# A change to a kernel

A Trainium2 kernel in raw Bass. Each change is traced through the code before it is run; then its result is given, and at the end why.

## The inputs

From the reference program:

~~~python
D_MODEL = 1024
BATCH = 1
SEQ = 512
DEPTH = 2
GRID_W = 64
CTX_LEN = 256
N_MIXERS = 4
EPS = 1e-6
ROPE_BASE = 10000.0
FOURIER_GROUPS = 8
DIFF_HEADS = 8
DIFF_HEAD_DIM = 64
DIFF_Q_BLOCK = 128
SSD_D_INNER = 2 * D_MODEL
SSD_HEAD_DIM = 64
SSD_HEADS = SSD_D_INNER // SSD_HEAD_DIM
SSD_STATE = 128
SSD_GROUPS = 8
SSD_CONV = 5
SSD_CONV_DIM = SSD_D_INNER + 2 * SSD_GROUPS * SSD_STATE
SSD_IN_DIM = SSD_D_INNER + SSD_CONV_DIM + 2 * SSD_HEADS
HGRN_HEAD_DIM = 128
HGRN_HEADS = D_MODEL // HGRN_HEAD_DIM
SCAN_CHUNK = 64
PEER_HEADS = 8
PEER_N_KEYS = 128
PEER_EXPERTS = PEER_N_KEYS ** 2
PEER_KEY_DIM = 256
PEER_TOPK = 16
PEER_BLOCK = 128
kernel_name = "hybrid_prefix_dit_fnet_diffattn_ssd_hgrn2_peer"
_drawn_inputs = setup_inputs
def setup_inputs(seed: int = 0) -> dict:
    key = jax.random.key(seed)
    ks = iter(jax.random.split(key, 40))
    D = D_MODEL
    def nrm(shape, scale):
        return jax.random.normal(next(ks), shape, jnp.float32) * scale
    def n_of(kind):
        return len(range(kind, DEPTH, N_MIXERS))
    nA, nB, nC, nD = n_of(0), n_of(1), n_of(2), n_of(3)
    dt0 = jnp.exp(jax.random.uniform(next(ks), (nC, 2, SSD_HEADS), jnp.float32,
                                     math.log(1e-3), math.log(1e-1)))
    return {
        "x": nrm((BATCH, SEQ, D), 1.0),
        "c": nrm((BATCH, D), 1.0),
        "ctx": nrm((BATCH, CTX_LEN, D), 1.0),
        "c_ctx": nrm((D,), 1.0),
        "w_mod": nrm((DEPTH, D, 6 * D), 0.5 * D ** -0.5),
        "b_mod": nrm((DEPTH, 6 * D), 0.02),
        "norm_g": 1.0 + nrm((DEPTH, 2, D), 0.02),
        "four_w_out": nrm((nA, D, D), D ** -0.5),
        "diff_w_in": nrm((nB, D, 3 * D), D ** -0.5),
        "diff_lam": nrm((nB, 4, DIFF_HEAD_DIM), 0.1),
        "diff_norm_g": 1.0 + nrm((nB, 2 * DIFF_HEAD_DIM), 0.02),
        "diff_w_out": nrm((nB, D, D), D ** -0.5),
        "ssd_w_in": nrm((nC, D, SSD_IN_DIM), D ** -0.5),
        "ssd_conv_w": nrm((nC, SSD_CONV, SSD_CONV_DIM), SSD_CONV ** -0.5),
        "ssd_conv_b": nrm((nC, SSD_CONV_DIM), 0.02),
        "ssd_a_log": jnp.log(jax.random.uniform(next(ks), (nC, 2, SSD_HEADS), jnp.float32, 1.0, 16.0)),
        "ssd_dt_bias": dt0 + jnp.log(-jnp.expm1(-dt0)),
        "ssd_d": 1.0 + nrm((nC, SSD_HEADS), 0.1),
        "ssd_norm_g": 1.0 + nrm((nC, SSD_D_INNER), 0.02),
        "ssd_w_out": nrm((nC, SSD_D_INNER, D), SSD_D_INNER ** -0.5),
        "hgrn_w_in": nrm((nD, D, 5 * D), D ** -0.5),
        "hgrn_lb": nrm((DEPTH, D), 0.1),
        "hgrn_norm_g": 1.0 + nrm((nD, D), 0.02),
        "hgrn_w_out": nrm((nD, D, D), D ** -0.5),
        "peer_wq": nrm((DEPTH, D, PEER_HEADS * PEER_KEY_DIM), D ** -0.5),
        "peer_keys": nrm((DEPTH, PEER_HEADS, 2, PEER_N_KEYS, PEER_KEY_DIM // 2), (PEER_KEY_DIM // 2) ** -0.5),
        "peer_u": nrm((DEPTH, PEER_EXPERTS, D), D ** -0.5),
        "peer_v": nrm((DEPTH, PEER_EXPERTS, D), 0.25),
        "final_g": 1.0 + nrm((D,), 0.02),
    }
def setup_inputs(seed=0):
    import zlib
    import numpy as np
    out = dict(_drawn_inputs(seed))
    spreads = {}
    factors = {'norm_g': 5.468, 'diff_lam': 2.69, 'diff_norm_g': 24.586, 'final_g': 7.412}
    for name, (base, spread) in spreads.items():
        noise = np.random.default_rng([zlib.crc32(name.encode()), seed]).standard_normal(out[name].shape)
        drawn = base * np.exp(spread * noise) if base else spread * noise
        out[name] = __import__('jax').numpy.asarray(drawn.astype(out[name].dtype))
    for name, factor in factors.items():
        out[name] = (out[name] * factor).astype(out[name].dtype)
    return out
~~~

## The kernel

This version passes the check below. Parts that the changes do not touch are left out, as marked.

~~~python
import concourse.bass as bass
from concourse import mybir
P = 128
D = 1024
KD = D // P
SEQ, CTX = 512, 256
LT, CT = SEQ // P, CTX // P
NT = LT + CT
GRID_W = 64
GROUPS = 8
HEADS, HEAD_DIM = 8, 64
ROPE_BASE = 10000.0
# ... lines 13 to 23 left out
EARLY = 4
LATE = 12 - EARLY
X_AT = 0
MOD2_AT = 6144
MOD1_AT = 12288
H_AT = 18432
# ... lines 30 to 36 left out
BIAS_AT = 34536
# ... lines 38 to 40 left out
YT_AT = 34536
WOUT_AT = 40680
# ... lines 43 to 84 left out
def build(nc, x, cc, w_mod, b_mod, norm_g, four_w, diff_w_in, diff_lam, diff_g, diff_w_out, peer_wq,
# ... lines 86 to 91 left out
    def at(off, *shape):
        n = 1
        for s in shape:
            n *= s
        v = A[:, off:off + n]
        if len(shape) == 2:
            v = v.rearrange("p (a b) -> p a b", b=shape[1])
        if len(shape) == 3:
            v = v.rearrange("p (a b c) -> p a b c", b=shape[1], c=shape[2])
        return v
    def bank(b, n=512):
        return PS[:, b * 512:b * 512 + n]
# ... lines 104 to 118 left out
    def sem(name):
        if name not in sems:
            sems[name] = nc.alloc_semaphore(name)
        return sems[name]
    def wait(eng, name, value):
        if not (isinstance(value, int) and value <= 0):
            eng.wait_ge(sem(name), value)
    sel = at(SEL_AT, 2 * P)[0:2, :]
    def mod_row(base, kind, stream):
        return at(base + kind * 2 * D + stream * D, D)
    def square_sums(tiles, junk, signal):
# ... lines 130 to 132 left out
        nc.scalar.activation(rstd[:, 0:tiles], ssq[:, 0:tiles], ACT.Sqrt, scale=1.0 / D, bias=eps
                             ).then_inc(sem(signal), 1)
    def modulation(i):
        n = f"m{i}_"
        wm = w_mod[i].rearrange("(k p) n -> p k n", p=P)
        bias = at(BIAS_AT, 2 * D)
        gains = at(NORM_G_AT, D)
        def weights(ch):
            return at(WMOD_AT + 4096 * ch, KD, 512)
# ... lines 142 to 146 left out
        with nc.Block() as block:
            @block.sync
            def _(sp):
                if i == 0:
                    sp.dma_start(c_in, cc).then_inc(sem("c_in"), 16)
                for ch in range(EARLY):
                    sp.dma_start(weights(ch), wm[:, :, ch * 512:(ch + 1) * 512]).then_inc(sem(n + f"w{ch}"), 16)
                    if ch == 1:
                        sp.dma_start(bias[0:2, :], b_mod[i:i + 1, 0:2 * D].to_broadcast([2, 2 * D])
                                     ).then_inc(sem(n + "tables"), 16)
                        sp.dma_start(sel, ident_rows).then_inc(sem(n + "tables"), 16)
                        sp.dma_start(ident_sb, ident).then_inc(sem(n + "tables"), 16)
                        sp.dma_start(gains, norm_g[i:i + 1, 0, :].to_broadcast([P, D])).then_inc(sem(n + "gains"), 16)
                if i == 0:
                    xt = x.rearrange("(t p) d -> p t d", p=P)
                    sp.dma_start(X[:, 0:LT, :], xt[:, 0:LT, :]).then_inc(sem("x_in"), 16)
                    sp.dma_start(X[:, LT:, :], xt[:, LT:, :]).then_inc(sem("x_in"), 16)
                    sp.dma_start(at(DFT_L_AT, 4096), dft_l).then_inc(sem("dft_in"), 16)
                    sp.dma_start(at(DFT_G_AT, 256), dft_g).then_inc(sem("dft_in"), 16)
            @block.tensor
            def _(pe):
                pe.wait_ge(sem("silu"), 1)
                def product(ch):
                    pe.wait_ge(sem(n + f"w{ch}"), 16)
                    for k in range(KD):
                        last = nc.tensor.matmul(bank(ch // 2)[0:2, :], silu_c[:, k, :], weights(ch)[:, k, :],
                                                start=(k == 0), stop=(k == KD - 1))
                    last.then_inc(sem(n + "product"), 1)
                def spread(ch):
                    wait(pe, n + "spread_out", ch - 1)
                    for s in range(2):
                        o = bank(2 + 2 * (ch % 2) + s)
                        if ch % 2:
                            last = nc.tensor.matmul(o, ones, acc(ch, s), start=True, stop=True)
                        else:
                            last = nc.tensor.matmul(o, sel[:, s * P:(s + 1) * P], row(ch), start=True, stop=True)
                    last.then_inc(sem(n + "spread"), 1)
                for ch in range(0, EARLY, 2):
                    product(ch)
                    if ch == 0:
                        pe.wait_ge(sem(n + "tables"), 48)
                    pe.wait_ge(sem(n + "row"), ch // 2 + 1)
                    spread(ch)
                    pe.wait_ge(sem(n + "acc"), ch // 2 + 1)
                    spread(ch + 1)
            @block.vector
            def _(dve):
                if i == 0:
                    nc.vector.memset(eps, EPS).then_inc(sem("eps"), 1)
                nc.vector.memset(ones, 1.0)
                dve.wait_ge(sem("silu"), 1)
                for ch in range(0, EARLY, 2):
                    dve.wait_ge(sem(n + f"w{ch + 1}"), 16)
                    for k in range(KD):
                        for s in range(2):
                            a, c, w = acc(ch + 1, s), silu_c[:, k, s:s + 1], weights(ch + 1)[:, k, :]
                            if k == 0:
                                nc.vector.tensor_scalar(a, w, c, None, ALU.mult)
                            else:
                                nc.vector.scalar_tensor_tensor(out=a, in0=w, scalar=c, in1=a, op0=ALU.mult, op1=ALU.add)
                        dve.drain()
                        if k == KD // 2:
                            dve.wait_ge(sem(n + "tables"), 48)
                            dve.wait_ge(sem(n + "product"), ch // 2 + 1)
                            nc.vector.tensor_tensor(row(ch), bank(ch // 2)[0:2, :], bias[0:2, ch * 512:(ch + 1) * 512],
                                                    ALU.add).then_inc(sem(n + "row"), 1)
                    for s in range(2):
                        a = acc(ch + 1, s)[0:1, :]
                        last = nc.vector.tensor_tensor(a, a, bias[0:1, (ch + 1) * 512:(ch + 2) * 512], ALU.add)
                    last.then_inc(sem(n + "acc"), 1)
                dve.wait_ge(sem(n + "rms"), 1)
                nc.vector.reciprocal(rstd[:, 0:NT], rstd[:, 0:NT])
                dve.wait_ge(sem(n + "gains"), 16)
                for half in range(2):
                    dve.wait_ge(sem(n + "spread_out"), EARLY - 1 + half)
                    for s in range(2):
                        v = mod_row(MOD1_AT, 1, s)[:, half * 512:(half + 1) * 512]
                        nc.vector.scalar_tensor_tensor(out=v, in0=v, scalar=1.0, in1=gains[:, half * 512:(half + 1) * 512],
                                                       op0=ALU.add, op1=ALU.mult)
            @block.scalar
            def _(act):
                def spread_out(ch):
                    act.wait_ge(sem(n + "spread"), ch + 1)
                    for s in range(2):
                        last = nc.scalar.copy(at(MOD1_AT + ch // 2 * 2 * D + s * D + ch % 2 * 512, 512),
                                              bank(2 + 2 * (ch % 2) + s))
                    last.then_inc(sem(n + "spread_out"), 1)
                if i == 0:
                    act.wait_ge(sem("c_in"), 16)
                    nc.scalar.activation(silu_c.rearrange("p k s -> p (k s)"), c_in, ACT.Silu
                                         ).then_inc(sem("silu"), 1)
                    act.wait_ge(sem("eps"), 1)
                else:
                    square_sums(NT, at(H_AT, D), n + "rms")
                for ch in range(EARLY):
                    spread_out(ch)
                    if i == 0 and ch == 2:
                        act.wait_ge(sem("x_in"), 32)
                        square_sums(NT, at(H_AT, D), n + "rms")
    ident_rows = rope[1]
    rope_t = rope[0]
    def late_streams(i):
        return 2 if i == 0 else 1
    def late_place(ch, s):
        kind, half = ch // 2, ch % 2
        return at((MOD1_AT if kind < 3 else MOD2_AT) + (kind % 3) * 2 * D + s * D + half * 512, 512)
    def late_weights(i, q):
        return at((LATE_W0_AT if i == 0 else LATE_W1_AT) + 2048 * (q % 2), KD // 2, 512)
    def late_acc(i, j, s):
        return at(((LATE_A0_AT, LATE_B0_AT) if i == 0 else (LATE_A1_AT, LATE_A1_AT + 512))[j % 2] + 512 * s, 512)
    def late_ones(i):
        return at(LATE_ONES0_AT if i == 0 else LATE_ONES1_AT, P)
    def late_gain(i):
# ... lines 260 to 276 stand in the diff
        w = late_weights(i, q)
        dve.wait_ge(sem(n + f"w{q % 2}"), 16 * (q // 2 + 1))
        if q % 2 == 0:
            wait(dve, n + "spread", j - 1)
        for k in range(KD // 2):
            for s in range(late_streams(i)):
                a, c = late_acc(i, j, s), silu_c[:, k0 + k, s:s + 1]
                if k0 + k == 0:
                    last = nc.vector.tensor_scalar(a, w[:, k, :], c, None, ALU.mult)
                else:
                    last = nc.vector.scalar_tensor_tensor(out=a, in0=w[:, k, :], scalar=c, in1=a,
                                                          op0=ALU.mult, op1=ALU.add)
            if k < KD // 2 - 1:
                dve.drain()
        last.then_inc(sem(n + "used"), 1)
        last = dve.drain()
        if q % 2:
            last.then_inc(sem(n + "sum"), 1)
    def late_spread(pe, i, j):
        n = f"m{i}_late_"
        pe.wait_ge(sem(n + "sum"), j + 1)
        wait(pe, n + "read", j)
        for s in range(late_streams(i)):
            last = nc.tensor.matmul(bank(5 + s), late_ones(i), late_acc(i, j, s), start=True, stop=True)
        last.then_inc(sem(n + "spread"), 1)
    def late_out(dve, i, j):
        n = f"m{i}_late_"
        ch = EARLY + j
        if j == 0:
            dve.wait_ge(sem(n + "bias"), 16 * (1 + 4 * late_streams(i)))
        dve.wait_ge(sem(n + "spread"), j + 1)
        for s in range(late_streams(i)):
            last = nc.vector.tensor_tensor(late_place(ch, s), late_place(ch, s), bank(5 + s), ALU.add)
        last.then_inc(sem(n + "read"), 1)
        if ch // 2 == 4:
            dve.drain()
            for s in range(late_streams(i)):
                nc.vector.scalar_tensor_tensor(out=late_place(ch, s), in0=late_place(ch, s), scalar=1.0,
                                               in1=late_gain(i)[:, ch % 2 * 512:(ch % 2 + 1) * 512],
                                               op0=ALU.add, op1=ALU.mult)
    def fourier_layer():
        H = at(H_AT, NT, D)
        dftL = at(DFT_L_AT, 2, LT, 512)
        dftC = at(DFT_C_AT, 2, CT, 256)
        dftG = at(DFT_G_AT, 2, P)
        wout = at(WOUT_AT, KD, D)
        YT = at(YT_AT, GROUPS, SEQ + CTX)
        res = at(RES_AT, D)
        def chan_out(act, g):
            act.wait_ge(sem("f_chan"), g + 1)
            nc.scalar.copy(YT[:, g, 0:SEQ], bank(3))
            nc.scalar.copy(YT[:, g, SEQ:], bank(4, 256)).then_inc(sem("f_chan_out"), 1)
        with nc.Block() as block:
            @block.sync
# ... lines 331 to 338 stand in the diff
            def _(act):
                for g in range(GROUPS):
                    act.wait_ge(sem("f_token"), g + 1)
                    wait(act, "f_chan", g - 1)
                    ab = at(AB_AT + 1536 * (g % 2), 2, 768)
                    nc.scalar.copy(ab[:, 0, 0:SEQ], bank(0))
                    nc.scalar.copy(ab[:, 1, 0:SEQ], bank(1))
                    nc.scalar.copy(ab[:, 0, SEQ:], bank(2, 256))
                    nc.scalar.copy(ab[:, 1, SEQ:], bank(7, 256)).then_inc(sem("f_parts"), 1)
                    if g >= 1:
                        chan_out(act, g - 1)
                chan_out(act, GROUPS - 1)
            @block.vector
            def _(dve):
                nc.vector.memset(late_ones(0), 1.0)
                for t in range(NT):
                    s = t // LT
                    nc.vector.scalar_tensor_tensor(out=H[:, t, :], in0=X[:, t, :], scalar=rstd[:, t:t + 1],
                                                   in1=mod_row(MOD1_AT, 1, s), op0=ALU.mult, op1=ALU.mult)
                    dve.drain()
                    nc.vector.tensor_tensor(H[:, t, :], H[:, t, :], mod_row(MOD1_AT, 0, s), ALU.add
                                            ).then_inc(sem("f_norm"), 1)
                for j in range(LATE):
                    late_sum(dve, 0, 2 * j)
                    if j >= 1:
                        late_out(dve, 0, j - 1)
                    late_sum(dve, 0, 2 * j + 1)
                late_out(dve, 0, LATE - 1)
                dve.drain()
                for t in range(NT):
                    dve.wait_ge(sem("f_out"), t + 1)
                    nc.vector.tensor_tensor(res, PS[:, 512 * (5 if t % 2 else 0):][:, 0:D],
                                            mod_row(MOD1_AT, 2, t // LT), ALU.mult).then_inc(sem("f_out_read"), 1)
                    dve.drain()
                    nc.vector.tensor_tensor(X[:, t, :], X[:, t, :], res, ALU.add)
                    dve.drain()
            @block.tensor
            def _(pe):
                def token_transform(g):
                    wait(pe, "f_parts", g)
                    for tab in range(2):
                        for k in range(LT):
                            nc.tensor.matmul(bank(tab), H[:, k, g * P:(g + 1) * P], dftL[:, tab, k, :],
                                             start=(k == 0), stop=(k == LT - 1))
                    if g == 0:
                        pe.wait_ge(sem("f_norm"), NT)
                    for tab in range(2):
                        for k in range(CT):
                            last = nc.tensor.matmul(bank(7 if tab else 2, 256),
                                                    H[:, LT + k, g * P:(g + 1) * P], dftC[:, tab, k, :],
                                                    start=(k == 0), stop=(k == CT - 1))
                    last.then_inc(sem("f_token"), 1)
                def channel_transform(g):
                    pe.wait_ge(sem("f_parts"), g + 1)
                    wait(pe, "f_chan_out", g)
                    ab = at(AB_AT + 1536 * (g % 2), 2, 768)
                    for o, lo, hi in ((bank(3), 0, SEQ), (bank(4, 256), SEQ, SEQ + CTX)):
                        for tab in range(2):
                            last = nc.tensor.matmul(o, dftG[:, tab, :], ab[:, tab, lo:hi],
                                                    start=(tab == 0), stop=(tab == 1))
                    last.then_inc(sem("f_chan"), 1)
                pe.wait_ge(sem("f_norm"), LT)
                pe.wait_ge(sem("dft_in"), 48)
                for g in range(GROUPS):
                    token_transform(g)
                    if g >= 1:
                        channel_transform(g - 1)
                    if g >= 2:
                        late_spread(pe, 0, g - 2)
# ... lines 408 to 424 stand in the diff
        V = at(V_AT, NT, D)
        KT = at(KT_AT, HEADS, SEQ + CTX)
        QT = at(QT_AT, HEADS, SEQ)
        htmp = at(V_AT, 2, D)
        rope_sb = at(ROPE_AT, LT, 2, 64)
        w_in = diff_w_in.rearrange("(k p) n -> p k n", p=P)
        QCH = [(0, LT), (1, LT), (2, NT), (3, NT), (4, NT), (5, NT)]
        STEPS = [(c, t) for c, n in QCH for t in range(n)]
        with nc.Block() as block:
            @block.sync
            def _(sp):
                sp.dma_start(at(ROPE_AT, LT * 128), rope_t).then_inc(sem("rope_in"), 16)
                for c in range(2):
                    sp.dma_start(at(WIN_AT + 4096 * c, KD, 512), w_in[:, :, c * 512:(c + 1) * 512]
                                 ).then_inc(sem(f"win{c}"), 16)
            @block.scalar
            def _(act):
                for t in range(NT):
                    act.wait_ge(sem("a_tr"), t + 1)
                    nc.scalar.copy(at(HT_AT + t * D, D), PS[:, (t % 2) * D:(t % 2 + 1) * D]
                                   ).then_inc(sem("a_tr_out"), 1)
            @block.vector
            def _(dve):
                for t in range(NT):
                    s = t // LT
                    wait(dve, "a_tr", t - 1)
                    nc.vector.scalar_tensor_tensor(out=htmp[:, t % 2, :], in0=X[:, t, :], scalar=rstd[:, t:t + 1],
                                                   in1=mod_row(MOD1_AT, 1, s), op0=ALU.mult, op1=ALU.mult)
                    dve.drain()
                    nc.vector.tensor_tensor(htmp[:, t % 2, :], htmp[:, t % 2, :], mod_row(MOD1_AT, 0, s), ALU.add
                                            ).then_inc(sem("a_norm"), 1)
            @block.tensor
            def _(pe):
                for t in range(NT):
                    pe.wait_ge(sem("a_norm"), t + 1)
                    wait(pe, "a_tr_out", t - 1)
                    for k in range(KD):
                        last = nc.tensor.transpose(PS[:, (t % 2) * D + k * P:(t % 2) * D + (k + 1) * P],
                                                   htmp[:, t % 2, k * P:(k + 1) * P], ident_sb)
                    last.then_inc(sem("a_tr"), 1)
        with nc.Block() as block:
            @block.sync
            def _(sp):
                done = 0
                for c, n in QCH:
                    if c >= 2:
                        sp.wait_ge(sem("p_mm"), done)
                        sp.dma_start(at(WIN_AT + 4096 * (c % 2), KD, 512), w_in[:, :, c * 512:(c + 1) * 512]
                                     ).then_inc(sem(f"win{c % 2}"), 16)
                        done += QCH[c - 1][1]
                    else:
                        done = QCH[0][1]
            @block.tensor
            def _(pe):
                def turn(i):
                    j = i
                    pe.wait_ge(sem("p_rot"), j + 1)
                    wait(pe, "p_turn_out", j - 1)
                    for q in range(4):
                        last = nc.tensor.transpose(bank(2 + j % 2)[:, q * P:(q + 1) * P],
                                                   at(ROT_AT + 512 * (j % 2), 512)[:, q * P:(q + 1) * P], ident_sb)
                    last.then_inc(sem("p_turn"), 1)
                for i, (c, t) in enumerate(STEPS):
                    pe.wait_ge(sem(f"win{c % 2}"), 16 * (c // 2 + 1))
                    wait(pe, "p_read", i - 1)
                    w = at(WIN_AT + 4096 * (c % 2), KD, 512)
                    for k in range(KD):
                        last = nc.tensor.matmul(bank(i % 2), HT[:, t, k, :], w[:, k, :],
                                                start=(k == 0), stop=(k == KD - 1))
                    last.then_inc(sem("p_mm"), 1)
                    if i >= 1 and STEPS[i - 1][0] < 4:
                        turn(i - 1)
                    if i >= 4 and i % 2 == 0 and (i - 4) // 2 < LATE:
                        late_spread(pe, 1, (i - 4) // 2)
            @block.gpsimd
            def _(pool):
                late_load(pool, 1)
            @block.vector
            def _(dve):
                nc.vector.memset(late_ones(1), 1.0)
                dve.wait_ge(sem("rope_in"), 16)
                for i, (c, t) in enumerate(STEPS):
                    if 2 <= i < 2 + 2 * LATE:
                        late_sum(dve, 1, i - 2)
                    if i >= 5 and i % 2 and (i - 5) // 2 < LATE:
                        late_out(dve, 1, (i - 5) // 2)
                    dve.wait_ge(sem("p_mm"), i + 1)
                    src = bank(i % 2)
                    if c >= 4:
                        nc.vector.tensor_copy(V[:, t, (c - 4) * 512:(c - 3) * 512], src).then_inc(sem("p_read"), 1)
                        continue
                    wait(dve, "p_turn", i - 1)
                    rot = at(ROT_AT + 512 * (i % 2), 512)
                    if t >= LT:
                        nc.vector.tensor_copy(rot, src).then_inc(sem("p_read"), 1)
                        nc.vector.drain().then_inc(sem("p_rot"), 1)
                        continue
                    cos = rope_sb[:, t, 0:1, :].to_broadcast([P, 8, 64])
# ... lines 523 to 528 left out
                    for a in range(2):
                        for b in range(2):
                            sb_ = sin[:, a, b, :].unsqueeze(1).to_broadcast([P, 8, 16])
# ... lines 532 to 534 left out
                    nc.vector.tensor_tensor(rot, rot, tmp, ALU.add).then_inc(sem("p_rot"), 1)
                    dve.drain()
            @block.scalar
            def _(act):
                for i, (c, t) in enumerate(STEPS):
# ... lines 540 to 543 left out
                    nc.scalar.copy(dst[:, h0:h0 + 4, t * P:(t + 1) * P],
                                   bank(2 + i % 2).rearrange("p (q n) -> p q n", n=P)).then_inc(sem("p_turn_out"), 1)
        scale = float(HEAD_DIM) ** -0.5
        K = SEQ + CTX
        wo = at(WO_AT, KD, D)
# ... lines 549 to 557 left out
        turn_ps, o_ps = bank(6, HALF * P), bank(7)
# ... lines 559 to 568 left out
        with nc.Block() as block:
            @block.sync
            def _(sp):
                sp.dma_start(lam_in, diff_lam.to_broadcast([P, 256])).then_inc(sem("lam_in"), 16)
                sp.dma_start(subg, diff_g.rearrange("a p -> p a")).then_inc(sem("lam_in"), 16)
                sp.dma_start(wo, diff_w_out.rearrange("(k p) n -> p k n", p=P)).then_inc(sem("wo_in"), 16)
            @block.tensor
            def _(pe):
# ... lines 577 to 595 left out
                def mix(h, first, end):
                    if first == 0:
                        pe.wait_ge(sem("t_turn_out"), 2 * LT * (h + 1))
                        wait(pe, "t_oT", h)
                    for k in range(first, end):
                        mm = nc.tensor.matmul(o_ps, V[:, k, h * P:(h + 1) * P], probT(h)[:, k, :],
                                              start=(k == 0), stop=(k == NT - 1))
                    if end == NT:
# ... lines 604 to 616 left out
                for h in range(HEADS):
                    pe.wait_ge(sem("t_sq"), h + 1)
                    last = nc.tensor.matmul(bank(0)[0:HEADS, :], into_row[:, h, :], SQ(h),
# ... lines 620 to 622 left out
                for h in range(HEADS):
                    wait(pe, "t_onorm", h - 1)
                    nc.tensor.matmul(bank(6 + h % 2), from_row[:, h, :], roots, start=True, stop=True
# ... lines 626 to 628 left out
                for m in range(LT):
                    wait(pe, "t_y_out", m - 1)
                    for half in range(2):
                        for h in range(HEADS):
                            last = nc.tensor.matmul(bank(2 * (m % 2) + half), OT(h)[:, m * P:(m + 1) * P],
                                                    wo[:, h, half * 512:(half + 1) * 512],
# ... lines 635 to 637 left out
            def _(act):
                def exponentials(i):
                    act.wait_ge(sem("t_max"), i + 1)
                    wait(act, "t_diff", i - 1)
                    for c in range(2):
                        last = nc.scalar.activation(prob(i)[:, c, :], score_ps(i)[:, c * K:(c + 1) * K], ACT.Exp,
                                                    scale=scale,
                                                    bias=neg_max[:, 2 * (i % 2) + c:2 * (i % 2) + c + 1],
# ... lines 646 to 668 left out
                nc.scalar.activation(roots, bank(0)[0:HEADS, :], ACT.Sqrt, scale=1.0 / P, bias=eps[0:HEADS, :]
                                     ).then_inc(sem("t_orms"), 1)
            @block.vector
            def _(dve):
# ... lines 673 to 677 left out
                nc.vector.tensor_copy(from_row, ident_sb[0:HEADS, 0:HEADS].unsqueeze(2).to_broadcast([HEADS, HEADS, P]))
                for j in range(2):
                    nc.vector.tensor_tensor_reduce(out=tmp[:, 0:64], in0=lam_in[:, 128 * j:128 * j + 64],
                                                   in1=lam_in[:, 128 * j + 64:128 * j + 128], scale=1.0, scalar=0.0,
                                                   op0=ALU.mult, op1=ALU.add, accum_out=lam[:, j:j + 1])
# ... lines 683 to 687 left out
                nc.vector.tensor_scalar(lam[:, 5:6], lam[:, 4:5], LAM_INIT, None, ALU.add)
# ... lines 689 to 713 left out
                for h in range(HEADS):
                    dve.wait_ge(sem("t_spread"), h + 1)
                    nc.vector.scalar_tensor_tensor(out=OT(h), in0=OT(h), scalar=subg, in1=bank(6 + h % 2),
                                                   op0=ALU.mult, op1=ALU.mult).then_inc(sem("t_onorm"), 1)
                for m in range(LT):
                    dve.wait_ge(sem("t_y"), m + 1)
                    nc.vector.tensor_tensor(tmp, PS[:, D * (m % 2):D * (m % 2 + 1)], mod_row(MOD1_AT, 2, 0), ALU.mult
                                            ).then_inc(sem("t_y_out"), 1)
                    dve.drain()
                    nc.vector.tensor_tensor(X[:, m, :], X[:, m, :], tmp, ALU.add)
                    dve.drain()
    def peer(layer, tiles):
        n_ = f"e{layer}_"
        S = lambda name: sem(n_ + name)
        W = lambda eng, name, value: wait(eng, n_ + name, value)
        def wait_apart(eng, name, value):
            W(eng, name, value)
            if not isinstance(value, int):
                eng.sem_inc(sem("seen"), 1)
        hcur, hnext = at(HCUR_AT, D), at(HNEXT_AT, D)
        hT = at(PHT_AT, KD, P)
# ... lines 735 to 740 left out
        wq = at(WQ_AT, KD * 2048)
# ... lines 742 to 749 left out
        part = small[:, 176:208]
# ... lines 751 to 764 left out
        acc, q_ps, qT_ps, s_ps = PS[:, 0:D], bank(2, 256), bank(3, 256), bank(4, 256)
        hT_ps = PS[:, 5 * 512:5 * 512 + D]
        def q_product(pe, r, head):
            W(pe, "wq", head * 16 + 16)
            for k in range(KD):
                last = nc.tensor.matmul(q_ps, hT[:, k, :], wq[:, ds(head * 256 + k * 2048, 256)],
                                        start=(k == 0), stop=(k == KD - 1))
# ... lines 772 to 807 left out
        def top_pairs(dve, r):
            nc.vector.tensor_tensor(cand.rearrange("p (a b) -> p a b", b=TOPK),
                                    top[:, 0:16].unsqueeze(2).to_broadcast([P, TOPK, TOPK]),
                                    top[:, 16:32].unsqueeze(1).to_broadcast([P, TOPK, TOPK]), ALU.add)
# ... lines 812 to 823 left out
        def expert_numbers(dve, r):
# ... lines 825 to 831 left out
            nc.vector.tensor_tensor(g3, rank.unsqueeze(2).to_broadcast([P, 32, TOPK]),
                                    iota_sb.unsqueeze(1).to_broadcast([P, 32, TOPK]), ALU.is_equal)
            dve.drain()
            for c in range(2):
                nc.vector.tensor_tensor(g3[:, 16 * c:16 * c + 16, :], g3[:, 16 * c:16 * c + 16, :],
                                        top_f[:, 16 * c:16 * c + 16].unsqueeze(1).to_broadcast([P, TOPK, TOPK]),
                                        ALU.mult)
            dve.drain()
            nc.vector.reduce_sum(part, g3, AX.X)
            dve.drain()
            W(dve, "idx_taken", r)
            nc.vector.scalar_tensor_tensor(out=idx_f, in0=part[:, 0:16], scalar=float(N_KEYS), in1=part[:, 16:32],
                                           op0=ALU.mult, op1=ALU.add).then_inc(S("idx"), 1)
# ... lines 845 to 849 left out
        def pe_unit(pe, u, next_head, route, first=None):
            if route:
                if first is not None:
                    turn_h(pe, first)
                    W(pe, "hT_out", first + 1)
                q_product(pe, u + 1, next_head)
            for b in range(BATCHES):
                W(pe, "diag", u * BATCHES + b + 1)
                for j in range(BATCH):
                    s = (b * BATCH + j) % SLOTS
                    for half in range(2):
                        last = nc.tensor.matmul(acc[:, half * 512:(half + 1) * 512], diag[:, s, :],
                                                ring[:, s, D + half * 512:D + (half + 1) * 512],
                                                start=False, stop=False, skip_group_check=True)
# ... lines 864 to 868 left out
        def act_unit(act, u, route, first=None):
            if route and first is not None:
                copy_h(act, first)
# ... lines 872 to 881 left out
        def dve_unit(dve, u, route):
# ... lines 883 to 891 left out
            for b in range(BATCHES):
                for j in range(b * BATCH, (b + 1) * BATCH):
                    W(dve, f"landed{j % SLOTS}", u * 32 + 16 * (j // SLOTS + 1))
                    last = nc.vector.tensor_tensor_reduce(out=ring[:, j % SLOTS, 0:D], in0=ring[:, j % SLOTS, 0:D], in1=hcur, scale=1.0,
                                                          scalar=0.0, op0=ALU.mult, op1=ALU.add,
# ... lines 897 to 922 left out
        def mod_of(t, kind):
            return A[:, ds((t // LT) * D + (MOD2_AT + kind * 2 * D), D)]
        def norm_act(act, t):
# ... lines 926 to 928 left out
            nc.scalar.activation(r1, s1, ACT.Sqrt, scale=1.0 / D, bias=eps).then_inc(S("rms"), 1)
        def norm_dve(dve, t):
# ... lines 931 to 936 left out
            nc.vector.tensor_tensor(hnext, hnext, mod_of(t, 0), ALU.add).then_inc(S("hnext"), 1)
        def turn_h(pe, t):
            W(pe, "hnext", t + 1)
            for k in range(KD):
# ... lines 941 to 948 left out
        def clear_acc(pe, t, last=False):
            if not last:
                W(pe, "acc_free", t + 1)
            for half in range(2):
                mm = nc.tensor.matmul(acc[:, half * 512:(half + 1) * 512], pid, zero.to_broadcast([P, 512]),
                                      start=not last, stop=last, skip_group_check=True)
            return mm
        def pe_tile(pe, t, route):
# ... lines 957 to 959 left out
            pe_unit(pe, t * PEER_HEADS + PEER_HEADS - 1, 0, route, first=t + 1)
            clear_acc(pe, t, last=True).then_inc(S("acc"), 1)
        def act_tile(act, t, route):
# ... lines 963 to 966 left out
            act_unit(act, t * PEER_HEADS + PEER_HEADS - 1, route, first=t + 1)
        def dve_tile(dve, t, route):
# ... lines 969 to 979 left out
            nc.vector.tensor_tensor(x_tile(t), x_tile(t), hnext, ALU.add).then_inc(S("x_out"), 1)
        with nc.Block() as block:
            @block.sync
            def _(sp):
                sp.dma_start(pid, ident).then_inc(S("tables"), 16)
                sp.dma_start(iota_sb, iota).then_inc(S("tables"), 16)
                sp.dma_start(keys, keys_t[layer]).then_inc(S("keys"), 16)
                for h in range(PEER_HEADS):
                    W(sp, "wq", 16 * h)
                    sp.dma_start(wq.rearrange("p (k n) -> p k n", k=KD)[:, :, h * 256:(h + 1) * 256],
# ... lines 990 to 1035 left out
    def last_norm():
        g = at(H_AT, D)
        y = at(H_AT + D, LT, D)
        with nc.Block() as block:
            @block.sync
            def _(sp):
                sp.dma_start(g, final_g.to_broadcast([P, D])).then_inc(sem("final_g_in"), 16)
                for t in range(LT):
                    sp.wait_ge(sem("l_done"), t + 1)
                    sp.dma_start(out[t * P:(t + 1) * P, :], y[:, t, :]).then_inc(sem("stored"), 16)
                sp.wait_ge(sem("stored"), 16 * LT)
# ... lines 1047 to 1065 left out
def kernel(**inputs):
# ... lines 1067 to 1073 left out
    def token_table(n):
        t = np.stack(dft(n, n, 1.0 / np.sqrt(n * (D // GROUPS))))
# ... lines 1076 to 1088 left out
    arrays = {
        "x": np.concatenate([g["x"][0], g["ctx"][0]], 0),
        "cc": np.stack([g["c"][0], g["c_ctx"]], 1).reshape(KD, P, 2).transpose(1, 0, 2).reshape(P, 2 * KD),
        "w_mod": g["w_mod"], "b_mod": g["b_mod"], "norm_g": g["norm_g"], "four_w": g["four_w_out"][0],
# ... lines 1093 to 1103 left out
    t = {k: nc.dram_tensor(k, v.shape, mybir.dt.from_np(v.dtype), kind="ExternalInput").ap() for k, v in arrays.items()}
    out = nc.dram_tensor("out", (SEQ, D), mybir.dt.float32, kind="ExternalOutput").ap()
    build(nc, t["x"], t["cc"], t["w_mod"], t["b_mod"], t["norm_g"], t["four_w"], t["diff_w_in"], t["diff_lam"],
# ... lines 1107 to 1110 left out
~~~

## The check

Each version is built for the chip and then run in the instruction-level simulator with its race detector on. The run must end, and the outputs must be finite and agree with the reference within bounds. A version can fail by a data race, a semaphore race, a deadlock, NaN or inf, wrong values, a read of memory that it has not written, or a refusal by the build. The simulator fills memory that was never written with NaN and refuses most reads of bytes that still belong to an earlier tile.

## Change 1, to the kernel above

~~~diff
--- before.py
+++ after.py
@@ -260,17 +260,19 @@
         return at(LATE_G0_AT if i == 0 else LATE_G1_AT, D)
     def late_load(eng, i):
         n = f"m{i}_late_"
-        eng.dma_start(late_gain(i), norm_g[i:i + 1, 1, :].to_broadcast([P, D])).then_inc(sem(n + "bias"), 16)
-        for kind in range(2, 6):
-            for s in range(late_streams(i)):
-                eng.dma_start(at((MOD1_AT if kind < 3 else MOD2_AT) + (kind % 3) * 2 * D + s * D, D),
-                              b_mod[i:i + 1, kind * D:(kind + 1) * D].to_broadcast([P, D])
-                              ).then_inc(sem(n + "bias"), 16)
         for q in range(2 * LATE):
             ch, k0 = EARLY + q // 2, q % 2 * (KD // 2)
             wait(eng, n + "used", q - 1)
             eng.dma_start(late_weights(i, q), w_mod[i].rearrange("(k p) n -> p k n", p=P)[
                 :, k0:k0 + KD // 2, ch * 512:(ch + 1) * 512]).then_inc(sem(n + f"w{q % 2}"), 16)
+            if q != 1:
+                continue
+            eng.dma_start(late_gain(i), norm_g[i:i + 1, 1, :].to_broadcast([P, D])).then_inc(sem(n + "bias"), 16)
+            for kind in range(2, 6):
+                for s in range(late_streams(i)):
+                    eng.dma_start(at((MOD1_AT if kind < 3 else MOD2_AT) + (kind % 3) * 2 * D + s * D, D),
+                                  b_mod[i:i + 1, kind * D:(kind + 1) * D].to_broadcast([P, D])
+                                  ).then_inc(sem(n + "bias"), 16)
     def late_sum(dve, i, q):
         n = f"m{i}_late_"
         j, k0 = q // 2, q % 2 * (KD // 2)
@@ -331,8 +333,8 @@
             def _(sp):
                 sp.dma_start(at(DFT_C_AT, 1024), dft_c).then_inc(sem("dft_in"), 16)
                 four = four_w.rearrange("(k p) n -> p k n", p=P)
+                late_load(sp, 0)
                 sp.dma_start(wout[:, 0:KD // 2, :], four[:, 0:KD // 2, :]).then_inc(sem("wout_in"), 16)
-                late_load(sp, 0)
                 sp.wait_ge(sem("m0_late_used"), 2 * LATE)
                 sp.dma_start(wout[:, KD // 2:, :], four[:, KD // 2:, :]).then_inc(sem("wout_in"), 16)
             @block.scalar
@@ -408,17 +410,21 @@
                 channel_transform(GROUPS - 1)
                 late_spread(pe, 0, LATE - 2)
                 late_spread(pe, 0, LATE - 1)
-                pe.wait_ge(sem("wout_in"), 32)
-                pe.wait_ge(sem("m0_late_read"), LATE)
+                pe.wait_ge(sem("wout_in"), 16)
                 pe.wait_ge(sem("f_chan_out"), GROUPS)
                 for t in range(NT):
                     wait(pe, "f_out_read", t - 1)
                     b = 5 if t % 2 else 0
-                    for half in range(2):
-                        for k in range(KD):
-                            last = nc.tensor.matmul(bank(b + half), YT[:, k, t * P:(t + 1) * P],
-                                                    wout[:, k, half * 512:(half + 1) * 512],
-                                                    start=(k == 0), stop=(k == KD - 1))
+                    if t == 1:
+                        pe.wait_ge(sem("m0_late_read"), LATE)
+                    for part in range(2):
+                        if t == 0 and part == 1:
+                            pe.wait_ge(sem("wout_in"), 32)
+                        for half in range(2):
+                            for k in range(part * KD // 2, (part + 1) * KD // 2):
+                                last = nc.tensor.matmul(bank(b + half), YT[:, k, t * P:(t + 1) * P],
+                                                        wout[:, k, half * 512:(half + 1) * 512],
+                                                        start=(k == 0), stop=(k == KD - 1), skip_group_check=True)
                     last.then_inc(sem("f_out"), 1)
     def attention_layer():
         HT = at(HT_AT, NT, KD, P)
~~~

### Trace

1. The diff, hunk by hunk.
   - Hunk 1 (`late_load`): the gain DMA and the `b_mod` DMAs, all on `m{i}_late_bias`, move from before the `q` loop to after the weight DMA of `q == 1`. Both layers use this function: `sp` for layer 0, `pool` for layer 1. Destinations are `late_gain(i)` and the MOD1/MOD2 rows.
   - Hunk 2 (sync queue of the Fourier block): `late_load(sp, 0)` now precedes the DMA of the first half of `wout`. The wait on `m0_late_used` and the second-half DMA stay last. Both halves increment `wout_in`.
   - Hunk 3 (tensor queue): the wait for `wout_in` 32 becomes 16, with 32 taken at `t == 0 and part == 1`. The wait on `m0_late_read` moves to `t == 1`. The `k` loop is split into two parts over two halves, and the matmuls get `skip_group_check=True`. Banks are 0,1 for even `t` and 5,6 for odd.

2. Hunk 1, first trips. LATE is 8, so `q` runs 0 to 15. At q=0 and q=1 the waits on `used` are for -1 and 0, which `wait` skips. Then `if q != 1: continue` lets the bias group through once, at q=1. At q=2 the queue waits for `used` 1, and at q=15 for 14. Could the consumer block before the bias is issued? `late_sum` for q=0 needs only `w0` 16, so `used` rises without the bias. `late_out` at j=0 waits for `16 * (1 + 4 * late_streams(i))`: 144 in layer 0 (1 + 4·2 = 9 DMAs) and 80 in layer 1 (1 + 4 = 5). The counts match the DMAs issued, and each is the total, so any completion order satisfies it only when all have landed.

3. Are the moved bias destinations read or written by someone earlier? The rows of kinds 2 to 5 are touched by `late_out`, whose first call follows that wait. The gain is read only for `ch // 2 == 4`, that is j=4 and 5, later still. The kind-2 read in the Fourier output, `mod_row(MOD1_AT, 2, t // LT)`, follows all `late_out` calls and a `dve.drain()`. In layer 1, `late_out` first runs at i=5 with `late_sum` of q=3 just ahead of it; q=3 needs its weight DMA after `used` 2, which is behind the bias issue on the same queue. Nothing there goes round in a circle.

4. Hunk 2, progress. The sync queue issues `dft_c`, then the late loads, then the first `wout` half once q=15 has been issued (`used` ≥ 14), then waits for `used` 16 and issues the second half. Does anything the late loads need wait on `wout_in`? `used` comes from `late_sum` on the vector queue, which depends on weights and on `spread`. `spread` comes from `late_spread`, for g=2..7 in the loop and then twice after it, all ahead of the tensor queue's first `wout_in` wait. `dft_in` 48 is covered by the `dft_c` DMA still issued first. No cycle appears.

5. The first `wout` half occupies columns 40680 to 44776 (4 × 1024), the second 44776 to 48872. YT runs from 34536 for 8 × 768 = 6144 columns, ending at 40680, so it is clear of both. The first half formerly was issued ahead of the late loads with no wait between them; issuing it later adds no overlap with their buffers. The second half keeps its `used` 16 wait.

6. Hunk 3, PSUM. At t=0 the banks are 0 and 1. Their last readers are the scalar copies of g=7, before `f_chan_out` 8 on the same in-order scalar queue; the tensor queue waits for `f_chan_out` GROUPS. Banks 5 and 6 are read by `late_out`, and t=1, the first use by the output product, waits for `m0_late_read` 8. At t=2, banks 0,1 need `f_out_read` 1. That closes each bank.

7. Does splitting `k` break accumulation? `part * KD // 2` gives 0 and 4; the ends are 4 and 8. Bank b+0 gets k 0..3, then b+1 gets k 0..3, then each gets 4..7. `start` falls at k=0 once per bank and clears only that bank, as the Trainium skill's "PSUM — Partial Sum Buffer" states for the zero region. The two open groups are in different banks, so the sums are complete. `last` is the k=7 matmul of half 1, the last in order.

8. Now `wout_in`. Which increments can meet `pe.wait_ge(sem("wout_in"), 16)`? Two DMAs raise it, both `.then_inc(sem("wout_in"), 16)`. Between them on the sync queue stands only `sp.wait_ge(sem("m0_late_used"), 2 * LATE)`, which comes from the vector engine and says nothing about the first half's landing. After q=15 is issued the first half is issued at once; it moves 2 MiB, while the second can be issued as soon as the last two `late_sum` calls are through. So both may be in flight.

9. Could the tensor engine's wait be over before the second half is issued? Nothing makes the second issue wait for the tensor queue's wait. Indeed the tensor queue arrives there after `late_spread(pe, 0, LATE - 1)`, which waits for `sum` 8, set after the `used` increment for q=15. So the second DMA is already allowed when the tensor engine begins its wait.

10. Does the shared queue order the two? The Trainium skill's "DMA: Bandwidth & Descriptors" says a semaphore counts up to 16 engines that finish independently, and that two DMAs in flight sharing one semaphore can let the lower threshold pass before the first has landed. The value 16 may therefore be made of, say, 10 steps from the first half and 6 from the second. The removed wait was for 32, the total of both, where the mix does not matter; the new 16 is a partial count. Other staged counts differ: for example, `w{q % 2}` has its earlier DMA consumed before the next issue through `used`, and `wq` has `W(sp, "wq", 16 * h)`.

11. Consequence: the matmuls with k 0..3 at t=0 can read `wout[:, 0:4, :]` while its DMA still writes. The wait of 32 before part 1 is sound, but comes too late for part 0. The unordered read is the consequence of the ambiguous wait, which is met first.

12. Weighing: order of the bias loads, PSUM banks, accumulation and progress all close. The one fault is the wait for 16 on `wout_in`, reachable by increments of either half with nothing ordering the two DMAs. It does not depend on a rare schedule for a detector that checks ordering. The forecast is a semaphore race at `pe.wait_ge(sem("wout_in"), 16)`, with a data race on the first `wout` half as its shadow.

Verdict before the run: it fails with a semaphore race (chance of passing: 7 in 100).

### Result

The version failed with a semaphore race.

~~~text
SemaphoreRace: PE (I-823) waits for semaphore $121 wout_in >= 16, which can be met by SP (I-264) (incremented it to 16) and also by SP (I-266) (incremented it to 32): on hardware the wait may pass after either.
~~~

## Trying a fix

Steps 8 to 10 found this fault. PE (I-823) is `pe.wait_ge(sem("wout_in"), 16)`; SP (I-264) and SP (I-266) are the two `wout` DMAs. The second must be issued only after the first has landed, so the sync queue has to wait for 16; this needs no further semaphore.

~~~diff
--- before.py
+++ after.py
@@ -337,4 +337,5 @@
                 sp.dma_start(wout[:, 0:KD // 2, :], four[:, 0:KD // 2, :]).then_inc(sem("wout_in"), 16)
                 sp.wait_ge(sem("m0_late_used"), 2 * LATE)
+                sp.wait_ge(sem("wout_in"), 16)
                 sp.dma_start(wout[:, KD // 2:, :], four[:, KD // 2:, :]).then_inc(sem("wout_in"), 16)
             @block.scalar
~~~

Now every increment of the second `wout` DMA comes after the 16 of the first, so 16 can only mean that k 0..3 has landed, and 32 still means both. The new wait cannot block: the first half is issued before it on the same queue and needs nothing from the tensor queue. Banks, sums and bias counts close as traced. What remains is a fault hidden behind this one, such as the interleaved groups or the late bias loads. Chance of passing: 93 in 100.

The patched version passed the check.

The run confirms the patch in simulation; it was not run on a chip. It cures the fault and gives up the overlap of the two `wout` DMAs. "must be issued only after the first has landed" is too strong: a semaphore per half would also do. "needs nothing from the tensor queue" is false: the late loads ahead of the first half wait for `used`, which needs `late_spread`; that stands before the `wout_in` wait, so nothing blocks.

## Why change 1 failed

An increment that a wait for a count did not count is safe if it is ordered after that wait or after the increments that the wait counted; here neither held. The Trainium skill's DMA page gives the chip's side of it: engine completions of a later DMA can fill the lower count. Before the change the wait asked for the total, 32, which no mixture reaches early.

A chip could be harmed too by that page's account: part 0 at `t == 0` could multiply stale or half-written rows of `wout[:, 0:4, :]` (not run).

The trace in hindsight. The forecast was right. Steps 8 to 10 decided it, and they hold. The result settles that the checker reports the ambiguous wait itself. The data race on the first half that steps 11 and 12 name as a consequence was not reported; the patched version does not have it, because there a count of 16 means that the first half has landed. Step 5's claim about the late buffers rests on addresses that are left out, and leans on the earlier unordered issue of the same DMA.

To carry over. When a wait on a semaphore shared by several DMAs is lowered from the total to a partial count, check that the increments of each later DMA are ordered after that wait or after the increments that it counts, or give each DMA its own semaphore. Issuing the later DMA after a wait for the earlier one's full count is one way to get that order; a wait on some other semaphore that says nothing about that DMA's landing does not supply that order.
